# A change to a kernel

A Trainium2 kernel in raw Bass for eight cores. Each change is traced through the code before it is run; then its result is given, and at the end why.

## The inputs

From the reference program:

~~~python
D_MODEL = 2048
BATCH = 1
SEQ = 8192
DEPTH = 2
MEM_LEN = 256
HEAD_DIM = 128
N_MIX_HEADS = D_MODEL // HEAD_DIM
MEM_HEADS = 4
MEM_W = MEM_HEADS * HEAD_DIM
ATTN_GROUPS = ((128, 1), (512, 4), (2048, 16))
ATTN_HEADS = N_MIX_HEADS - MEM_HEADS
HEADS_PER_GROUP = ATTN_HEADS // len(ATTN_GROUPS)
ATTN_W = ATTN_HEADS * HEAD_DIM
ATTN_OUT_W = HEADS_PER_GROUP * HEAD_DIM
BLK = 128
SGU_GROUPS = ATTN_HEADS
SGU_GROUP_DIM = HEAD_DIM
SGU_W = SGU_GROUPS * SGU_GROUP_DIM
SGU_CHUNK = 128
ROT_DIM = HEAD_DIM // 4
ROPE_THETA = 500000.0
FFN_HIDDEN = ((8 * D_MODEL // 3 + 255) // 256) * 256
NORM_EPS = 1e-6
LN_EPS = 1e-5
NEG_INF = -1e30
kernel_name = 'hybrid_dilated_attn_gmlp_memory_trunk'
def setup_inputs(seed: int = 0) -> dict:
    key = jax.random.key(seed)
    ks = jax.random.split(key, 24)
    n_a = (DEPTH + 1) // 2
    n_b = DEPTH // 2
    def dense(k, shape, fan_in):
        return jax.random.normal(k, shape, jnp.float32) * (fan_in ** -0.5)
    def gain(k, shape):
        return 1.0 + 0.02 * jax.random.normal(k, shape, jnp.float32)
    def small(k, shape):
        return 0.02 * jax.random.normal(k, shape, jnp.float32)
    x = jax.random.normal(ks[0], (BATCH, SEQ, D_MODEL), jnp.float32)
    mem = jax.random.normal(ks[1], (BATCH, MEM_LEN, D_MODEL), jnp.float32)
    offset = jax.random.randint(ks[2], (BATCH, 1), 0, 4096, dtype=jnp.int32)
    positions = offset + jnp.arange(SEQ, dtype=jnp.int32)[None, :]
    return {
        'x': x,
        'mem': mem,
        'positions': positions,
        'mix_norm': gain(ks[3], (DEPTH, D_MODEL)),
        'mem_norm': gain(ks[4], (DEPTH, D_MODEL)),
        'w_mem_kv': dense(ks[5], (DEPTH, D_MODEL, 2 * MEM_W), D_MODEL),
        'ffn_norm': gain(ks[6], (DEPTH, D_MODEL)),
        'w_gate': dense(ks[7], (DEPTH, D_MODEL, FFN_HIDDEN), D_MODEL),
        'w_up': dense(ks[8], (DEPTH, D_MODEL, FFN_HIDDEN), D_MODEL),
        'w_down': dense(ks[9], (DEPTH, FFN_HIDDEN, D_MODEL), FFN_HIDDEN),
        'attn_w_in': dense(ks[10], (n_a, D_MODEL, 3 * ATTN_W + MEM_W), D_MODEL),
        'attn_w_out': dense(ks[11], (n_a, ATTN_OUT_W + MEM_W, D_MODEL), ATTN_OUT_W + MEM_W),
        'sgu_w_in': dense(ks[12], (n_b, D_MODEL, 2 * SGU_W + MEM_W), D_MODEL),
        'sgu_ln_g': gain(ks[13], (n_b, SGU_W)),
        'sgu_ln_b': small(ks[14], (n_b, SGU_W)),
        'sgu_w_spatial': dense(ks[15], (n_b, SGU_GROUPS, SGU_CHUNK, SGU_CHUNK), SGU_CHUNK),
        'sgu_b_spatial': gain(ks[16], (n_b, SGU_GROUPS, SGU_CHUNK)),
        'sgu_w_out': dense(ks[17], (n_b, SGU_W + MEM_W, D_MODEL), SGU_W + MEM_W),
        'final_norm': gain(ks[18], (D_MODEL,)),
    }
~~~

## The kernel

This version passes the check below. Parts that the changes do not touch are left out, as marked.

~~~python
import heapq
import numpy as np
import concourse.bass as bass
import concourse.mybir as mybir
from contextlib import ExitStack
from concourse.bass_utils import run_bass_kernel_spmd
F32 = mybir.dt.float32
BF16 = mybir.dt.bfloat16
F16 = mybir.dt.float16
I32 = mybir.dt.int32
AF = mybir.ActivationFunctionType
ALU = mybir.AluOpType
NCORES = 8
TOK = 1024
DM = 2048
# ... lines 16 to 19 left out
KB = 1024
# ... lines 21 to 23 left out
class Op:
    __slots__ = ("eng", "ins", "wr", "dur", "deps", "raw", "prio", "slot", "cnt", "pos", "start",
                 "end", "cons", "after", "follow", "nd", "lat", "tbl", "waits", "sig", "clk", "ready", "land")
class Prog:
# ... lines 28 to 80 left out
        o.after = list(after)
# ... lines 82 to 160 left out
    def sync(self):
        know = {e: {} for e in ENGS}
        for o in self.glob:
# ... lines 164 to 166 left out
            for d, raw in o.deps.items():
# ... lines 168 to 179 left out
            for key, (val, d) in need.items():
                implied = False
                for key2, (val2, d2) in need.items():
                    if key2 != key and d2.clk.get(key, 0) >= val:
# ... lines 184 to 239 left out
class Buf:
    def __init__(self, nc, name, off, nbytes, dt, parts=128, arena=None):
        self.off, self.nbytes = off, nbytes
        self.es = 2 if dt in (BF16, F16) else 4
# ... lines 244 to 253 left out
    def r(self, lo=0, hi=None):
        hi = self.n if hi is None else hi
        return ("S", self.off + lo * self.es, self.off + hi * self.es)
    def r3(self, nb, stride, lo, hi):
        return [("S", self.off + (b * stride + lo) * self.es, self.off + (b * stride + hi) * self.es) for b in range(nb)]
XB = [("g3", 0, 512), ("g3", 1, 512), ("g3", 2, 512), ("g3", 3, 512), ("g2", 0, 512), ("g1", 0, 128),
      ("own", 0, 512), ("own", 1, 512)]
XOFF = np.concatenate([[0], np.cumsum([16 * b[2] for b in XB])]).tolist()
W0_V = {2: (0, 1), 1: (4, 5), 0: (8, 9)}
W0_K = {2: (2, 3), 1: (6, 7), 0: (10, 11)}
W0_QM = (12, 13)
# ... lines 265 to 271 stand in the diff
BPLACE = [[(185, 7, 121, 0, 136, 17, 128), (114, 178, 185, 168, 121, 18, 136), (128, 10, 112, 0, 175, 18, 120),
           (144, 189, 128, 152, 112, 18, 175), (120, 0, 145, 11, 183, 129, 190), (113, 152, 122, 169, 129, 145, 183)],
          [(185, 9, 120, 0, 136, 17, 129), (178, 154, 185, 143, 17, 119, 136), (9, 0, 40, 126, 150, 184, 176),
           (134, 158, 10, 168, 40, 184, 150), (127, 3, 120, 176, 135, 10, 35), (154, 192, 127, 113, 120, 0, 10)]]
UPLACE = [[[(32, 39), (25, 199.46875), (161, 143), (192, 149)], [(40, 26), (32, 183), (136, 198.71875), (167, 160)],
           [(26, 18), (41, 33), (136, 199.46875), (176, 159)]],
# ... lines 278 to 280 left out
def build():
    nc = bass.Bass("TRN2", target_bir_lowering=False)
    P = Prog(nc)
    def din(name, shape, dt=F32):
        return nc.dram_tensor(name, list(shape), dt, kind="ExternalInput").ap()
    xo = din("xo", [TOK, DM])
# ... lines 287 to 293 left out
    gfin_d = din("gfin", [128, DM])
    w0 = din("w0", [26, 128, 4096])
    wo0 = din("wo0", [4, 128, 4096])
    wkv = din("wkv", [8, 128, 4096])
    w1 = din("w1", [14, 128, 4096])
    wo1 = din("wo1", [8, 128, 4096])
    wgu = din("wgu", [88, 128, 4096])
    wd = din("wd", [2, 128, NFF * DM])
    lngb_d = din("lngb", [128, 24])
    bsp_d = din("bsp", [128, 1536])
    wst_d = din("wst", [128, 1536])
# ... lines 305 to 311 stand in the diff
        return Buf(nc, name, off, nbytes, dt, arena=arena)
    arenas = [(nc.alloc_sbuf_tensor_at(f"units{i}", [128, n], F16, offset=BASE + lo), lo)
              for i, (lo, n) in enumerate(((0, 24 * KB), (112 * KB, 46 * KB + 384)))]
    def unit_arena(off):
        return arenas[off >= 112 * KB]
    xs = sb("xs", 48 * KB, 64 * KB, F32)
# ... lines 318 to 321 left out
    tabs = {b: sb(f"tab{b}", o_ * KB, 4 * KB, F32) for b, o_ in ((0, 136), (1, 140), (2, 144), (3, 148), (4, 192), (6, 54), (7, 58))}
# ... lines 323 to 333 left out
    hTq = sb("hTq", 0, 32 * KB, F16)
    Sq = [sb(f"Sq{i}", (128 + 8 * i) * KB, 8 * KB, F16) for i in range(3)]
    fring = [sb(f"fr{i}", o_ * KB, 8 * KB, F16) for i, o_ in enumerate((112, 184, 120, 192))]
    fT = [sb(f"ft{i}", o_ * KB, 8 * KB, F16) for i, o_ in enumerate((152, 160))]
    fst = [sb(f"fs{i}", 40 * KB + 4096 * i, 4096, F16) for i in range(2)]
    snap = [sb(f"snap{i}", 168 * KB + 2048 * i, 2048, F32) for i in range(6)]
    upb = [sb(f"upb{i}", 180 * KB + 1024 * i, 1024, F16) for i in range(4)]
    sgb = [sb(f"sgb{i}", 200 * KB + 1024 * i, 1024, F16) for i in range(3)]
    gfin = sb("gfin", 134 * KB, 8 * KB, F32)
    G1 = sb("G1", 152 * KB, 32 * KB, F16)
    memT1p = sb("memT1p", 160 * KB, 8 * KB, F16)
# ... lines 345 to 353 stand in the diff
    wsT = sb("wsT", 200 * KB, 3 * KB, F16)
    onesh = sb("onesh", 188 * KB, 256, F16)
    tV = [sb(f"tV{i}", o_ * KB, 4 * KB, F16) for i, o_ in enumerate((200, 184, 188))]
    tU = sb("tU", 40 * KB, 8 * KB, F16)
    snv = sb("snv", 152 * KB, 32 * KB, F32)
    snapU = [sb(f"snu{i}", (192 + 2 * i) * KB, 2 * KB, F32) for i in range(4)]
    ut = [sb(f"ut{i}", o_ * KB, KB, F16) for i, o_ in enumerate((203, 38, 39))]
    memKTs = [sb("memKT0", 180 * KB, 2048), sb("memKT1", 184 * KB, 2048, F16)]
    memVs = [sb("memV0", 182 * KB, 2048), sb("memV1", 186 * KB, 2048)]
    pts = [[sb(f"pt{l}_{i}", o_ * KB + 1024 * i, 1024) for i in range(3 - l)] for l, o_ in enumerate((192, 188))]
    rdm = sb("rdm", 190 * KB, 2048, F32)
    pm = [sb(f"pm{i}", 195 * KB + 1024 * i, 1024) for i in range(2)]
    xnA = [sb(f"xnA{i}", 192 * KB + 4096 * i, 4096, F16) for i in range(2)]
    xnB = [sb("xnB0", 44 * KB, 4096, F16), sb("xnB1", 40 * KB, 4096, F16)]
# ... lines 368 to 383 left out
    idh = sb("idh", o, 256, F16)
# ... lines 385 to 389 left out
    def bankb(b):
        return psall[:, b, :].bitcast(F16)
# ... lines 392 to 403 left out
    def kreg(k):
        return ("K", k)
# ... lines 406 to 415 left out
    def dve(f, rd, wr, n, acc=1, **kw):
        return P.op("dve", f, rd, wr, dvet(n, acc), **kw)
    def spdma(f, rd, wr, slot, mb, **kw):
        return P.op("sp", f, rd, wr, mb / 0.33, slot=slot, **kw)
    def pooldma(f, rd, wr, slot, mb, **kw):
        return P.op("pool", f, rd, wr, mb / 0.33, slot=slot, **kw)
    class Ring:
        order = (96, 104, 112, 120)
        n = 0
        bufs = {}
        gen = {}
        def load(self, src, half=False, at=None, parts=1):
# ... lines 428 to 430 left out
            key = (at, half)
            if key not in self.bufs:
                self.bufs[key] = sb(f"ring{at}_{int(half)}", at * KB, 8 * KB, F16 if half else BF16)
            self.gen[at] = self.gen.get(at, 0) + 1
            rb = self.bufs[key]
            if parts == 1:
                pooldma(lambda g: g.dma_start(out=rb.ap, in_=src), [], [rb.r()], f"w{at}", 2.1)
                return rb
            n = rb.n // parts
            return rb, [(lambda i=i: pooldma(lambda g: g.dma_start(out=rb[i * n:(i + 1) * n], in_=src[:, i * n:(i + 1) * n]), [],
# ... lines 441 to 451 left out
    def interleave(a, b):
        na, nb = len(a), len(b)
        j = 0
        for i, f in enumerate(a):
            f()
            while j < nb and (j + 1) * na <= (i + 1) * nb:
                b[j]()
                j += 1
        while j < nb:
            b[j]()
            j += 1
    dve(lambda v: v.memset(eps_ap, EPS), [], [kreg("eps")], 1)
    dve(lambda v: v.memset(ones, 1.0), [], [ON_R], 128)
    dve(lambda v: v.memset(wsrc.ap, 1.0), [], [wsrc.r()], 512)
    act(lambda a: a.activation(out=small[254:255], in_=eps_ap, func=AF.Sin), [kreg("eps")], [kreg("warm")], 1, tbl="sin")
    spdma(lambda q: q.dma_start(out=gT.ap, in_=gT_d), [], [gT.r()], "c1", 0.1)
    spdma(lambda q: q.dma_start(out=invf, in_=invf_d), [], [kreg("invf")], "c3", 0.1)
# ... lines 469 to 492 left out
        for lo, src, sc, rg in ((0, tcm, 1.0, []), (n, tang, invf[qs, 1:2], [kreg("invf")])):
# ... lines 494 to 555 left out
        def front(after=()):
# ... lines 557 to 570 left out
            def f():
                lo = k * step + base
                dst = sg[lo:lo + n]
                f_ = lambda v: v.scalar_tensor_tensor(out=dst, in0=dst, scalar=gT[g0 + k:g0 + k + 1], in1=rb[0:n], op0=ALU.mult, op1=ALU.mult)
                if own is None:
                    dve(f_, [sg.r(lo, lo + n), rb.r(0, n), gT.r()], [sg.r(lo, lo + n)], n)
                else:
                    dve(f_, [sg.r(lo, lo + n), rb.r(0, n), gT.r()], [sg.r(lo, lo + n)], n)
# ... lines 579 to 655 left out
            def f():
                b = nextbank(P0B)
                for k0 in range(0, 16, 2):
                    v_mm(b, tt, k0)
                v_out(b, tt)
# ... lines 661 to 671 left out
            def f():
                w = weights(("k", gi, u // 2), w0[W0_K[gi][u // 2]])
                b = nextbank(P0B)
                c0 = (u % 2) * 128
                for hf in range(2):
                    pe([(lambda t, k=k: t.matmul(bank(b)[:, 0:n], w[k * 256 + c0:k * 256 + c0 + 128], hb[k * n:(k + 1) * n],
                                                 start=(k == 0), stop=(k == 15))) for k in range(hf * 8, hf * 8 + 8)],
                       [w.r(), hb.r(hf * 8 * n, (hf + 1) * 8 * n)], [PB(b)], n)
                def tile(hd):
                    lo = hd * HALO + TILE0[bi] * 128
                    return KTh[lo:lo + n], [KTh.r(lo, lo + n)]
                if u == 0:
                    put.append(rotary(b, bi, 128))
                    return
                copy_rows(b, n, None, *tile(u - 1), 0, 1)
                copy_rows(b, n, 0, *tile(3), u, 1)
                put[0](u - 1, *tile(u - 1), 1)
                if u == 3:
                    put[0](3, *tile(3), 1)
# ... lines 691 to 701 left out
    def own_v(gi):
        units = []
        def unit(j):
            def f():
                ws = [weights(("v", gi, h), w0[W0_V[gi][h]]) for h in range(2)]
                b = nextbank(P0B)
                for hf in range(2):
                    pe([(lambda t, k=k, hf=hf: t.matmul(
                        bank(b), own_tile(hT[k * TOK:(k + 1) * TOK], gi, j), ws[hf][(k % 8) * 512:(k % 8 + 1) * 512],
                        start=(hf == 0 and k == 0), stop=(hf == 1 and k == 15))) for k in range(hf * 8, hf * 8 + 8)],
                       [ws[hf].r(), hT.r(hf * 8 * TOK, (hf + 1) * 8 * TOK)], [PB(b)], 512)
                lo = (gi * 8 + j) * 512
                act(lambda a: a.copy(out=Vo[lo:lo + 512], in_=bank(b)), [PB(b)], [Vo.r(lo, lo + 512)], 512)
            return f
        return [unit(j) for j in range(8)]
    def mem_units(layer, mT, KT, VT):
        units = []
        def kunit(m):
            def f():
                w = weights(("mk", layer, m // 2), wkv[layer * 4 + m // 2])
                b = nextbank(P0B)
                c0 = (m % 2) * 128
                pe([(lambda t, k=k: t.matmul(bank(b)[:, 0:256], w[k * 256 + c0:k * 256 + c0 + 128], mT[k * 256:(k + 1) * 256],
                                             start=(k == 0), stop=(k == 15))) for k in range(16)],
                   [w.r(), mT.r(0, 4096)], [PB(b)], 256)
                act(lambda a: a.copy(out=KT[m * 256:(m + 1) * 256], in_=bank(b)[:, 0:256]), [PB(b)],
                    [KT.r(m * 256, (m + 1) * 256)], 256)
            return f
        def vunit(mt):
            def f():
                ws = [weights(("mv", layer, h), wkv[layer * 4 + 2 + h]) for h in range(2)]
                b = nextbank(P0B)
                for hf in range(2):
                    pe([(lambda t, k=k, hf=hf: t.matmul(bank(b), mT[(hf * 8 + k) * 256 + mt * 128:(hf * 8 + k) * 256 + mt * 128 + 128],
                                                 ws[hf][k * 512:(k + 1) * 512], start=(hf == 0 and k == 0), stop=(hf == 1 and k == 7)))
                        for k in range(8)], [ws[hf].r(), mT.r(0, 4096)], [PB(b)], 512)
                act(lambda a: a.copy(out=VT[mt * 512:(mt + 1) * 512], in_=bank(b)), [PB(b)],
                    [VT.r(mt * 512, (mt + 1) * 512)], 512)
            return f
        return [kunit(m) for m in range(4)] + [vunit(mt) for mt in range(2)]
    def qk_units(s):
# ... lines 743 to 745 left out
        def unit(x, u, th):
            def f():
                pc, c = divmod(x * 3 + u, 2)
                w = weights(("qk", s, pc), w0[W0_S + s * 3 + pc])
                b = nextbank(OB)
                proj(b, 512, [(lambda t, k=k: t.matmul(
                    bank(b), w[k * 256 + c * 128:k * 256 + c * 128 + 128], hT[k * TOK + th * 512:k * TOK + th * 512 + 512],
                    start=(k == 0), stop=(k == 15))) for k in range(16)], [w.r()] + hT.r3(16, TOK, th * 512, th * 512 + 512))
                def tile(i):
                    row = x * 3 + i
                    lo = row * TOK
                    st = (1, 4, 8)[row // 2] if row % 2 else 16
                    m = 512 // st
                    dst = qk[lo:lo + TOK].rearrange("p (r m) -> p r m", r=st)[:, :, th * m:(th + 1) * m] if st > 1 else qk[lo + th * 512:lo + th * 512 + 512]
                    return dst, qk.r3(st, 2 * m, lo + th * m, lo + (th + 1) * m), st
                def copy(i, src, to):
                    dst, rg, st = tile(i)
                    copy_rows(b, 512, src, dst, rg, to, st)
                if u == 0:
                    put[x, th] = rotary(b, 6 + th, 96)
                    copy(2, 3, 1)
                    return
                copy(u - 1, None, 0)
                copy(2, 0, u + 1)
                put[x, th](u - 1, *tile(u - 1))
                if u == 2:
                    put[x, th](2, *tile(2))
# ... lines 773 to 780 left out
            def f():
                w = weights(("qm", m // 2), w0[W0_QM[m // 2]])
                c = m % 2
                b = nextbank(OB)
                proj(b, 512, [(lambda t, k=k: t.matmul(
                    bank(b), w[k * 256 + c * 128:k * 256 + c * 128 + 128], hT[k * TOK + th * 512:k * TOK + th * 512 + 512],
                    start=(k == 0), stop=(k == 15))) for k in range(16)], [w.r()] + hT.r3(16, TOK, th * 512, th * 512 + 512))
                lo = m * TOK + th * 512
                act(lambda a: a.copy(out=qmT[lo:lo + 512].rearrange("p (t r i) -> p t r i", t=4, i=8),
                                     in_=bank(b).rearrange("p (t i r) -> p t r i", i=8, r=16)), [PB(b)], [qmT.r(lo, lo + 512)], 512)
# ... lines 791 to 910 left out
    def attend(s):
# ... lines 912 to 923 left out
        def batch(gi, items, masks):
# ... lines 925 to 956 left out
            def pv():
                mm2 = []
                for (kv, q_ap, nq, pvs), off in zip(items, offs):
                    for (h, c0, ncl, acc_ap, den_ap) in pvs:
                        rhs = q[off + c0:off + c0 + ncl]
                        s1 = ("a", h) not in touched
# ... lines 963 to 1006 left out
    def x_load(t, after=()):
# ... lines 1008 to 1023 left out
    def add_x(b, t, j):
        xa = xs[t * DM + j * 512:t * DM + j * 512 + 512]
        xr = xs.r(t * DM + j * 512, t * DM + j * 512 + 512)
# ... lines 1027 to 1075 left out
    def quads(c):
        cs = slice(c * 128, (c + 1) * 128)
        a11, a12, a21, a22 = (quarter(th, hf)[:, :, cs] for th in range(2) for hf in range(2))
        s1, s2, s4 = (S3[i][:, :, cs] for i in range(3))
# ... lines 1080 to 1083 left out
        def tt(out, x, y_, op, rd, wr):
            dve(lambda v: v.tensor_tensor(out=out, in0=x, in1=y_, op=op), rd, wr, 1024, 2)
        tt(s1, a21, a22, ALU.add, hr(1, 0) + hr(1, 1), sr(0))
        tt(a21, a11, a21, ALU.subtract, hr(0, 0) + hr(1, 0), hr(1, 0))
        tt(s2, s1, a11, ALU.subtract, sr(0) + hr(0, 0), sr(1))
        tt(s4, a12, s2, ALU.subtract, hr(0, 1) + sr(1), sr(2))
    OUTB = (0, 1, 2, 3)
    def oproj0(t, j):
        b = nextbank(OUTB)
        mm = [(lambda t_, k=k, i=i: t_.matmul(bank(b), attnT[k * TOK + t * 128:k * TOK + t * 128 + 128],
                                              wso[j][k * 512:k * 512 + 512], start=(i == 0), stop=(i == 7)))
              for i, k in enumerate((4, 5, 6, 7, 0, 1, 2, 3))]
# ... lines 1096 to 1124 left out
    def ffn(layer, tiles_done, half_done):
        bufs = {}
# ... lines 1127 to 1129 left out
        done_ = set()
        def pump():
            prog = True
            while prog:
                prog = False
                held_ = []
                for e in list(todo_):
                    key, lo, hi, req, fn = e
                    if all(r in done_ for r in req) and not any(a < hi and lo < b for a, b in live.values()) \
# ... lines 1139 to 1141 left out
                        done_.add(key)
# ... lines 1143 to 1149 left out
        def retire(*keys):
            for k in keys:
                del live[k]
            pump()
        def rslot(p):
            return (((2, 1), (1, 2))[layer], ((3, 0), (0, 3))[layer])[p // 2 % 2][p % 2]
        def load_pair(i):
            for p in (2 * i, 2 * i + 1):
                rb = bufs[p] = fring[rslot(p)]
                pooldma(lambda g_, rb=rb, p=p: g_.dma_start(out=rb.ap, in_=wgu[layer * NFF + p]), [], [rb.r()], f"f{rslot(p)}", 2.1)
        def mem1_kv(x):
            w = memw
            def one(c):
                b = 6 + c
                so, sr = mst[x // 2][c * 256:(c + 1) * 256], mst[0].r(c * 256, (c + 1) * 256)
                if x < 2:
                    mm = [(lambda t, k=k: t.matmul(bank(b)[:, 0:256], w[k * 256 + c * 128:k * 256 + c * 128 + 128], memT1[k * 256:(k + 1) * 256],
                                                   start=(k == 0), stop=(k == 15))) for k in range(16)]
                    dst, key = mk1d[:, (2 * x + c) * 256:(2 * x + c + 1) * 256], f"mk1d{2 * x + c}"
                else:
                    mm = [(lambda t, k=k: t.matmul(bank(b)[:, 0:256], memT1[k * 256 + c * 128:k * 256 + c * 128 + 128], w[k * 256:(k + 1) * 256],
                                                   start=(k == 0), stop=(k == 15))) for k in range(16)]
                    lo = c * 512 + (x - 2) * 256
                    dst, key = mv1d[:, lo:lo + 256], f"mv1d{c}{x - 2}"
                pe(mm, [w.r(), memT1.r()], [PB(b)], 256)
                act(lambda a: a.copy(out=so, in_=bank(b)[:, 0:256]), [PB(b)], [sr], 256)
                spdma(lambda q: q.dma_start(out=dst, in_=so), [sr], [kreg(key)], f"mk{c}", 0.07)
            for c in range(2):
                one(c)
        def tsum(p):
            w, T = bufs[p], fT[p % 2]
            dve(lambda v: v.tensor_tensor(out=T[0:2048], in0=w[1024:3072], in1=w[0:2048], op=ALU.subtract),
                [w.r(0, 3072)], [T.r(0, 2048)], 2048, 2)
            dve(lambda v: v.tensor_tensor(out=T[2048:3072], in0=w[2048:3072], in1=T[0:1024], op=ALU.subtract),
                [w.r(2048, 3072), T.r(0, 1024)], [T.r(2048, 3072)], 1024, 2)
            return dve(lambda v: v.tensor_tensor(out=T[3072:4096], in0=w[3072:4096], in1=T[2048:3072], op=ALU.subtract),
                       [w.r(3072, 4096), T.r(2048, 3072)], [T.r(3072, 4096)], 1024, 2)
        def take(pool, ctr):
            ctr[0] += 1
            return pool[ctr[0] % len(pool)]
        up_i = [0]
        def groups(i):
            return ((0, 1, 2), (3, 1, 0))[i] if i < 2 else ((1, 2, 0), (2, 0, 1), (0, 1, 2))[(i - 2) % 3]
        z_i = [0]
        t_i = [0]
        anchor = []
# ... lines 1196 to 1214 stand in the diff
            def S(i):
                return (lambda k: A2[i][k * 256:(k + 1) * 256], [A2[i].r()])
            def q(b, h, W, wr, mv, first=False):
                g_, rg = mv
                pe([(lambda t, k=k: t.matmul(bank(b)[:, h * 256:(h + 1) * 256], W[:, k * 128:(k + 1) * 128], g_(k), start=(first and k == 0), stop=False,
                                             skip_group_check=True)) for k in range(4)], [wr] + rg, [PB(b)], 256)
            def t_(i):
                return T[i * 512:(i + 1) * 512], T.r(i * 512, (i + 1) * 512)
            def a():
                q(Z, 0, half(pw, 0), rgs[0], raw(0, 0), True)
                q(Z, 1, *t_(0), S(0))
                act(lambda a: a.copy(out=bank(P_).rearrange("p (a c) -> p a c", c=256), in_=bank(Z)[:, 0:256].unsqueeze(1).to_broadcast([128, 2, 256])),
                    [PB(Z)], [PB(P_)], 512)
                act(lambda a: a.copy(out=s5.ap, in_=bank(Z)[:, 256:512]), [PB(Z)], [s5.r()], 256)
            def b():
                q(P_, 1, *t_(2), S(1))
                q(P_, 0, half(pw, 1), rgs[0], raw(1, 0))
                dve(lambda v: v.tensor_tensor(out=bank(Q_)[:, 0:256], in0=bank(P_)[:, 256:512], in1=s5.ap, op=ALU.add), [PB(P_), s5.r()], [PB(Q_)], 256)
            def c():
                q(P_, 1, *t_(1), S(3))
                q(Q_, 0, half(qw, 1), rgs[1], S(2))
# ... lines 1236 to 1242 stand in the diff
            A = {(kh, h): (q4[:, kh * 4:kh * 4 + 4, h * 256:(h + 1) * 256],
                           [hq_r(hf * 8 + kh * 4 + k, th * 512 + h * 256, 256) for k in range(4)]) for kh in range(2) for h in range(2)}
            S = [(b_.ap.rearrange("p (k t) -> p k t", t=256), [b_.r()]) for b_ in a2b[f]]
            for o_, x, y_, op in ((S[0], A[0, 1], A[1, 1], ALU.add), (S[1], S[0], A[0, 0], ALU.subtract), (S[2], A[1, 0], S[1], ALU.subtract),
                                  (S[3], A[0, 0], A[0, 1], ALU.subtract)):
                dve(lambda v, o_=o_, x=x, y_=y_, op=op: v.tensor_tensor(out=o_[0], in0=x[0], in1=y_[0], op=op), x[1] + y_[1], o_[1], 1024, 2, after=[anchor[0]])
        def steps(p):
            w, T = bufs[p], fT[p % 2]
            X, Y, V = (2 * g_ + p % 2 for g_ in groups(p // 2))
            sb_ = fst[p // 2 % 2]
            def prod(b, W, blk, mv, first, last):
                f, rg = mv
                pe([(lambda t, k=k: t.matmul(bank(b), W[blk * 1024 + k * 128:blk * 1024 + k * 128 + 128], f(k),
                                             start=(first and k == 0), stop=(last and k == 7), skip_group_check=True)) for k in range(8)],
                   [W.r(blk * 1024, blk * 1024 + 1024)] + rg, [PB(b)], 512)
            def snapshot(b):
                s_ = take(snap, sn_i)
                act(lambda a: a.copy(out=s_.ap, in_=bank(b)), [PB(b)], [s_.r()], 512)
                return s_
# ... lines 1262 to 1269 left out
            def f1():
                prod(X, w, 0, hq(0, 0), True, False)
                st["s1"] = snapshot(X)
            def f2():
                prod(Y, w, 3, hq(1, 0), True, True)
                u = st["u0"] = take(upb, up_i)
                s1 = st["s1"]
                dve(lambda v: v.tensor_tensor(out=u.ap, in0=bank(Y), in1=s1.ap, op=ALU.add), [PB(Y), s1.r()], [u.r()], 512)
            def f3():
                prod(X, T, 2, sq_(1), False, False)
                st["s2"] = snapshot(X)
            def f4():
                prod(V, T, 1, hq(0, 1), True, False)
                st["s7"] = snapshot(V)
            def f5():
                prod(X, T, 0, sq_(0), False, False)
                s7 = st["g1"] = st["s7"]
                dve(lambda v: v.tensor_tensor(out=s7.ap, in0=bank(X), in1=s7.ap, op=ALU.add), [PB(X), s7.r()], [s7.r()], 512)
            def f6():
                prod(V, T, 3, hq(1, 1), False, True)
                u = take(upb, up_i)
                s2, g1 = st["s2"], st["g1"]
                dve(lambda v: v.tensor_tensor(out=u.ap, in0=bank(V), in1=s2.ap, op=ALU.add), [PB(V), s2.r()], [u.r()], 512)
                hidden(1, g1.ap, g1.r(), u)
            def f7():
                prod(X, w, 2, sq_(2), False, True)
                hidden(0, bank(X), PB(X), st["u0"])
                if p % 2:
                    stored.append(spdma(lambda q: q.dma_start(out=hid[:, :, (p - 1) * 256:(p + 1) * 256].rearrange("t p c -> p t c"),
                                                              in_=sb_.ap.rearrange("p (t c) -> p t c", t=4)), [sb_.r()],
                                        [kreg(f"hid{p - 1}"), kreg(f"hid{p}")], f"h{p // 2 % 2}", 0.55, land=4.0 if p < NFF - 4 else 9.0))
            def snap1():
                st["s1"] = snapshot(X)
            def up0():
                u = st["u0"] = take(upb, up_i)
                s1 = st["s1"]
# ... lines 1306 to 1314 stand in the diff
            X, Y, V = ((2 * g_, 2 * g_ + 1) for g_ in groups(i))
# ... lines 1316 to 1328 stand in the diff
        BS = {(n, k): sb(f"b{layer}_{n}_{k}", o_ * KB, DGROUPS[steps_[n][0]][1] * 512, F16) for n in range(6) for k, o_ in zip(BKEYS, BPLACE[layer][n])}
        due = [0.0]
        def need(n, tp, late=False):
            due[0] += 0.01
            return down0[0] + 200.0 * (4 * n + tp) + (6.0 if late and n == 0 else -100.0) + due[0]
# ... lines 1334 to 1336 left out
        def unit_want(g, tp):
# ... lines 1338 to 1345 left out
            def load():
                spdma(lambda q: q.dma_start(out=u.ap, in_=hid[tp][:, f0 * 256:(f0 + G) * 256]),
                      [kreg(f"hid{f0 + k}") for k in range(G)], [u.r(), kreg(f"unit{g}_{tp}")], f"u{tp}", G * 0.066)
            def tt(out, x, y_, op, rd, wr):
                dve(lambda v: v.tensor_tensor(out=out, in0=x, in1=y_, op=op), rd, wr, n, 2, prio=need(2 * g, tp))
            def s1():
                tt(s_[0], a21, a22, ALU.add, r[0, 1] + r[1, 1], [sr[0]])
            def s23():
                tt(s_[1], s_[0], a11, ALU.subtract, [sr[0]] + r[0, 0], [sr[1]])
                tt(a21, a11, a21, ALU.subtract, r[0, 0] + r[0, 1], r[0, 1])
            def s4():
                tt(s_[2], a12, s_[1], ALU.subtract, r[1, 0] + [sr[1]], [sr[2]])
            want(("U", g, tp), u, 0, G * 256, [("hid", f0 + G - 1)], load)
            want(("U1", g, tp), v_, 0, n, [("U", g, tp)], s1)
            want(("U2", g, tp), v_, n, 2 * n, [("U1", g, tp)], s23)
            want(("U3", g, tp), v_, 2 * n, 3 * n, [("U2", g, tp)], s4)
        def step_want(n):
            G = DGROUPS[steps_[n][0]][1]
            w_ = G * 256
            base = DGROUPS[steps_[n][0]][0] * DM + steps_[n][1] * G * 1024
            def load(key):
                o_ = base + ("B11", "B21", "B12", "B22").index(key) * w_
                b_ = BS[n, key]
                want((n, key), b_, 0, w_, [], lambda: pooldma(lambda q: q.dma_start(out=b_.ap, in_=wd[layer][:, o_:o_ + w_]),
                                                              [kreg("unit0_3")] if n == 1 else [], [b_.r()],
                                                              f"b{key}", G * 0.131))
            def sum_(x, y_, o_):
                last = o_ == "T4"
                mark = [kreg("lastsum")] if n == 5 and last else []
                x, y_, o_ = (BS[n, k] for k in (x, y_, o_))
                c = G * 64
                for i in range(4):
                    sl = slice(i * c, (i + 1) * c)
                    dve(lambda v, sl=sl: v.tensor_tensor(out=o_[sl], in0=x[sl], in1=y_[sl], op=ALU.subtract),
                        [x.r(sl.start, sl.stop), y_.r(sl.start, sl.stop)], [o_.r(sl.start, sl.stop)] + mark, c, 2, prio=need(n, 0, last))
            def t2():
                sum_("B22", "T1", "T2")
                sum_("B22", "B12", "B12")
                done_.add((n, "T3"))
# ... lines 1385 to 1390 left out
        def dsets(n, tps):
# ... lines 1392 to 1398 left out
            def A(kh, h):
                return (lambda u, k: u[0][(kh * hG + k) * 256 + h * 128:(kh * hG + k) * 256 + h * 128 + 128], lambda u: uq(u[0], G, kh, h), "U")
            def S(i):
                o_ = i * hG * 128
                return (lambda u, k: u[1][o_ + k * 128:o_ + k * 128 + 128], lambda u: [u[1].r(o_, o_ + hG * 128)], f"U{i + 1}")
            def prod(b, a_, u, key, first, last):
                f, rg, _ = a_
                w = BS[n, key]
                pe([(lambda t, k=k: t.matmul(bank(b), f(u, k), w[k * 512:(k + 1) * 512], start=(first and k == 0), stop=(last and k == hG - 1),
                                             skip_group_check=True)) for k in range(hG)], [w.r()] + rg(u), [PB(b)], 512)
            j1, j2 = 2 * jp, 2 * jp + 1
            prods = ((0, A(0, 0), "B11", True, False, 0, j1), (1, A(1, 0), "B21", True, True, 0, j1),
                     (0, S(1), "T2", False, False, 1, j1), (2, A(0, 1), "B12", True, False, 1, j2),
                     (0, S(0), "T1", False, False, 1, j2), (2, A(1, 1), "T4", False, True, 1, j1),
                     (0, S(2), "B22", False, True, 0, j2))
            for i in (0, 3, 2, 4, 6, 1, 5) if n == 0 else range(7):
                b, a_, key, first, last, dt, j = prods[i]
                for tp in tps:
# ... lines 1417 to 1421 left out
                    if tp == 3:
                        retire((n, key))
                    if jp == 1 and i in (2, 4, 5, 6):
                        retire((("U2", "U1", "U", "U3")[(2, 4, 5, 6).index(i)], g, tp))
        def fits(*bufs_):
            for b in bufs_:
                r = b.r()
                assert not any(a < r[2] and r[1] < e for a, e in live.values())
        def hold(key, buf):
            live[key] = buf.r()[1:]
# ... lines 1432 to 1443 stand in the diff
                down0[0] = P.prio + 1000.0
                for th in range(2):
                    for hf in range(2):
                        live["q", th, hf] = hTq.r((th * 2 + hf) * 4096, (th * 2 + hf + 1) * 4096)[1:]
                for j in range(3):
                    hold(("S", j), Sq[j])
                for j in range(4):
                    hold(("fr", j), fring[j])
                for j in range(2):
                    hold(("ft", j), fT[j])
                    hold(("fs", j), fst[j])
                for k, bl in (("sn", snap), ("up", upb), ("sg", sgb)):
                    for j, b in enumerate(bl):
                        hold((k, j), b)
                done_.add(("hid", DGROUPS[0][1] - 1))
# ... lines 1459 to 1461 left out
            if i == NPAIR - 1:
                break
            if i == 0:
                a_, b_, c_, d_ = (steps(q) for q in range(4))
                todo = [a_[0], b_[0], a_[1], b_[1], c_[9], d_[9], c_[10], d_[10]] + [f[j] for j in range(2, 7) for f in (a_, b_)]
            elif i == 1:
                todo = [f[j] for j in (7, 8, 2, 3, 4, 5, 6) for f in (c_, d_)]
# ... lines 1469 to 1503 stand in the diff
            retire((("q", 0, 0), ("q", 0, 1), ("S", 1), ("q", 1, 0), ("S", 0), ("q", 1, 1), ("S", 2))[i])
            if i == 5:
                retire(("ft", 0), ("ft", 1))
        retire(("fr", rslot(NFF - 2)), ("fr", rslot(NFF - 1)), ("fs", (NPAIR - 1) % 2))
        retire(*[("sn", i) for i in range(6)], *[("up", i) for i in range(4)], *[("sg", i) for i in range(3)])
        for g in range(3):
            done_.add(("hid", sum(DGROUPS[g]) - 1))
        pump()
        for n, (g, jp) in enumerate(steps_):
# ... lines 1513 to 1535 left out
    def done0(tp, fits):
        if tp in (1, 2):
            at = (32, 192)[tp - 1]
            fits(sb("", at * KB, 8 * KB, F16, unit_arena(at * KB)))
# ... lines 1540 to 1544 left out
    def blocks_v(cb):
        w0_, w1_ = wv[cb]
        def raw(w, c):
            return (lambda k: w[k * 512 + c * 256:k * 512 + c * 256 + 256], w.ap.rearrange("p (k c) -> p k c", c=512)[:, :, c * 256:c * 256 + 256],
                    [w.r(k * 512 + c * 256, k * 512 + c * 256 + 256) for k in range(8)])
        def t_(i):
            return (lambda k: tV[i][k * 256:(k + 1) * 256], tV[i].ap.rearrange("p (k c) -> p k c", c=256), [tV[i].r()])
        return {"B11": raw(w0_, 0), "B12": raw(w0_, 1), "B21": raw(w1_, 0), "B22": raw(w1_, 1), "T1": t_(0), "T2": t_(1), "T4": t_(2)}
    def sums_v(B):
        for o_, x, y_ in (("T1", "B12", "B11"), ("T2", "B22", "T1"), ("B12", "B22", "B12"), ("T4", "B21", "T2")):
            dve(lambda v, o_=o_, x=x, y_=y_: v.tensor_tensor(out=B[o_][1], in0=B[x][1], in1=B[y_][1], op=ALU.subtract),
                B[x][2] + B[y_][2], B[o_][2], 2048, 2)
# ... lines 1557 to 1559 left out
        t0, st = ts[0], ts[1] - ts[0]
        ap = G1.ap.rearrange("p (t r) -> p t r", r=2048)[:, t0:t0 + st + 1:st, lo:lo + n]
        return ap, [G1.r(t * 2048 + lo, t * 2048 + lo + n) for t in ts]
    def v_unit(cb, B, pair):
        X, Y = vset[0] % 4, 4 + vset[0] % 2
        V = Y
        vset[0] += 1
        st = {}
        def A(hf, th):
# ... lines 1569 to 1572 left out
        def prod(b, a_, key, first, last):
            f, rg = a_
            w, _, wr = B[key]
            for i, t in enumerate(pair):
                pe([(lambda e, k=k, i=i, t=t: e.matmul(bank(b)[:, i * 256:(i + 1) * 256], f(k, t), w(k), start=(first and i == 0 and k == 0),
                                             stop=(last and i == 1 and k == 7), skip_group_check=True)) for k in range(8)],
                   wr + rg, [PB(b)], 256)
        def snapshot(b):
            i = sv_i[0] % 4
            sv_i[0] += 1
            ap = snv.ap.rearrange("p (t r) -> p t r", r=1024)[:, 2 * i:2 * i + 2, 768:1024]
            rg = [snv.r(t * 1024 + 768, (t + 1) * 1024) for t in (2 * i, 2 * i + 1)]
            act(lambda a: a.copy(out=ap, in_=two(bank(b))), [PB(b)], rg, 512)
            return ap, rg
# ... lines 1587 to 1597 left out
        def add(dst, a_, a_r, s_):
            dve(lambda v: v.tensor_tensor(out=dst[0], in0=a_, in1=s_[0], op=ALU.add), a_r + s_[1], dst[1], 512)
            gelu(dst, dst[0], dst[1])
        def f1():
            prod(X, A(0, 0), "B11", True, False)
            st["s1"] = snapshot(X)
        def f2():
            prod(Y, A(1, 0), "B21", True, True)
            add(fin(0, 0), two(bank(Y)), [PB(Y)], st["s1"])
        def f3():
            prod(X, S(1), "T2", False, False)
            st["s2"] = snapshot(X)
        def f4():
            prod(V, A(0, 1), "B12", True, False)
            st["s7"] = snapshot(V)
        def f5():
            prod(X, S(0), "T1", False, False)
            g1 = snapshot(X)
            add(fin(1, 1), g1[0], g1[1], st["s7"])
        def f6():
# ... lines 1618 to 1620 left out
        def f7():
# ... lines 1622 to 1630 left out
    def v_units(cb):
        B = blocks_v(cb)
# ... lines 1633 to 1690 left out
    def tsum_u(w):
        T = tU
# ... lines 1693 to 1697 left out
    def piece_u(w, rows, gated):
        T = tU
        o_ = pb_i[0] % 4
        X, Y, V = ((0, 1, 2), (3, 0, 1), (2, 3, 0), (1, 2, 3))[o_]
        pb_i[0] += 1
        st = {}
        def A(hf, th):
# ... lines 1705 to 1707 left out
        def prod(b, W, blk, mv, first, last):
            f, rg = mv
# ... lines 1710 to 1714 left out
        def snapshot(b):
            s_ = snapU[su_i[0] % 4]
            su_i[0] += 1
            act(lambda a: a.copy(out=s_.ap, in_=bank(b)), [PB(b)], [s_.r()], 512)
            return s_
# ... lines 1720 to 1757 left out
    def mem_pair(ms):
        for th in range(2):
            for m in ms:
                ap, rg = g_row(12 + m, th)
# ... lines 1762 to 1823 left out
    def scale_g(t, lo, n):
        xa, xr = xs[t * DM + lo:t * DM + lo + n], xs.r(t * DM + lo, t * DM + lo + n)
        P.op("pool", lambda g: g.tensor_tensor(out=xa, in0=xa, in1=gfin[lo:lo + n], op=ALU.mult), [xr, gfin.r(lo, lo + n), kreg("lastsum")], [xr], n * 2.2e-3 + 0.2)
    def done1(tp, fits):
        for t in (2 * tp + 1, 2 * tp):
            rs, rs_r = rs_of(sq_part(t, junkB[1], 1024, 2048), ea[t])
            for h in range(2):
                lo = t * DM + h * 1024
                xa, xr = xs[lo:lo + 1024], xs.r(lo, lo + 1024)
# ... lines 1833 to 1856 left out
def _cmat():
# ... lines 1858 to 1866 left out
    m1 = [by(prev, 16, 8), by(both, 16, 16), by(own, 16, 8)]
# ... lines 1868 to 1884 left out
def _prep(inp):
    f = lambda a: np.ascontiguousarray(np.asarray(a, dtype=np.float32))
    rg = lambda a, n: np.arange(a, a + n)
# ... lines 1888 to 1890 left out
    half = 16
# ... lines 1892 to 1907 left out
    pw = []
    pgu = []
    pd = []
    for l in range(2):
# ... lines 1912 to 1917 left out
        g_, u_ = np.asarray(inp["w_gate"][l], np.float32), np.asarray(inp["w_up"][l], np.float32)
# ... lines 1919 to 1929 left out
    p1 = []
# ... lines 1931 to 1935 left out
        p1.append(np.concatenate([_piece(w1, 0, 8, a), _piece(w1, 0, 8, b), _piece(w1, 1024, 8, b), _piece(w1, 1024, 8, a)], axis=1))
# ... lines 1937 to 1989 left out
~~~

## The check

Each version is built for the chip and then run in the instruction-level simulator with its race detector on. The run must end, and the outputs must be finite and agree with the reference within bounds. A version can fail by a data race, a semaphore race, a deadlock, NaN or inf, wrong values, a read of memory that it has not written, or a refusal by the build. The simulator fills memory that was never written with NaN and refuses most reads of bytes that still belong to an earlier tile.

## Change 1, to the kernel above

~~~diff
--- before.py
+++ after.py
@@ -265,7 +265,8 @@
 W0_S = 14
 NFF = FF // 128
 NPAIR = NFF // 2
-L2 = ("f1", "f2")
+L2 = ("f1", "f2", "f4")
+PARK = 3
 L2_FROM = (6, 3)
 DGROUPS = [(0, 14), (14, 16), (30, 14)]
 BKEYS = ("B11", "B21", "B12", "B22", "T1", "T2", "T4")
@@ -305,7 +306,7 @@
     y = nc.dram_tensor("y", [TOK, DM], F32, kind="ExternalOutput").ap()
     mk1d = nc.dram_tensor("mk1d", [128, 1024], F16).ap()
     mv1d = nc.dram_tensor("mv1d", [128, 1024], BF16).ap()
-    xpark = nc.dram_tensor("xpark", [128, 4 * DM], F32).ap()
+    xpark = nc.dram_tensor("xpark", [128, (8 - PARK) * DM], F32).ap()
     m1x = nc.dram_tensor("m1x", [128, 4096], F16).ap()
     hid = nc.dram_tensor("hid", [4, 128, NFF * 256], F16).ap()
     def sb(name, off, nbytes, dt=BF16, arena=None):
@@ -345,9 +346,10 @@
     memT1 = sb("memT1", 96 * KB, 8 * KB, F16)
     memw = sb("memw", 32 * KB, 8 * KB, F16)
     mst = [sb("mst", 203 * KB, 1024, F16), sb("msv", 203 * KB, 1024)]
-    a2b = {f: [sb(f"a2{f}{i}", (80 + 8 * j + 2 * i) * KB, 2 * KB, F16) for i in range(4)] for j, f in enumerate(L2)}
+    a2b = {f: [sb(f"a2{f}{i}", (72 + 8 * j + 2 * i) * KB, 2 * KB, F16) for i in range(4)] for j, f in enumerate(L2)}
     t2b = [sb(f"t2b{i}", (96 + 4 * i) * KB, 4 * KB, F16) for i in range(3)]
-    s5b = [sb(f"s5b{i}", (108 + i) * KB, KB, F32) for i in range(2)]
+    t2w = sb("t2w", 96 * KB, 8 * KB, F16)
+    s5b = [sb(f"s5b{i}", (108 + i) * KB, KB, F32) for i in range(3)]
     rsh = sb("rsh", 197 * KB, 256, F32)
     wsrc = sb("wsrc", 196 * KB, 1024)
     Btab = sb("Btab", 32 * KB, 6 * KB, F32)
@@ -1196,19 +1198,12 @@
         stored = []
         def deeper(f, ws, rgs, pq):
             P_, Q_ = pq
-            Z = 6 + z_i[0] % 2
-            s5 = s5b[z_i[0] % 2]
+            n = L2.index(f)
+            Z, s5, T = 6 + z_i[0] % 2, s5b[n], t2b[n]
             z_i[0] += 1
-            T = t2b[t_i[0] % 3]
-            t_i[0] += 1
             (pw, qw), A2 = ws, a2b[f]
             th, hf = {"f1": (0, 0), "f2": (0, 1), "f4": (1, 0)}[f]
             half = lambda w, h: w[:, h * 512:(h + 1) * 512]
-            def sums():
-                for o_, x, xr, y_, yr in ((0, half(qw, 0), rgs[1], half(pw, 0), rgs[0]), (1, half(qw, 1), rgs[1], half(qw, 0), rgs[1]),
-                                          (2, half(qw, 1), rgs[1], T[0:512], T.r(0, 512)), (3, half(pw, 1), rgs[0], T[1024:1536], T.r(1024, 1536))):
-                    to = T[o_ * 512:(o_ + 1) * 512]
-                    dve(lambda v, to=to, x=x, y_=y_: v.tensor_tensor(out=to, in0=x, in1=y_, op=ALU.subtract), [xr, yr], [T.r(o_ * 512, (o_ + 1) * 512)], 512, 2)
             def raw(kh, h):
                 return (lambda k: hTq[hq_(hf * 8 + kh * 4 + k, th * 512 + h * 256, 256)],
                         [hq_r(hf * 8 + kh * 4 + k, th * 512 + h * 256, 256) for k in range(4)])
@@ -1236,7 +1231,18 @@
                 dve(lambda v: v.tensor_tensor(out=bank(Q_)[:, 256:512], in0=bank(P_)[:, 256:512], in1=s5.ap, op=ALU.add), [PB(P_), s5.r()], [PB(Q_)], 256)
             def d():
                 q(P_, 1, *t_(3), raw(1, 1))
-            return sums, [a, b, c, d]
+            return [a, b, c, d]
+        def deep_weights(ws, T, blocks, o):
+            nb = len(blocks)
+            st = blocks[-1] - blocks[0] if nb > 1 else 1
+            rg = lambda b_, h: [b_.r(k * 1024 + h * 512, k * 1024 + (h + 1) * 512) for k in blocks]
+            half = lambda b_, h: (b_.ap.rearrange("p (b c) -> p b c", c=1024)[:, blocks[0]:blocks[-1] + 1:st, h * 512:(h + 1) * 512], rg(b_, h))
+            to = lambda i: (T.ap.rearrange("p (b c) -> p b c", c=2048)[:, o:o + nb, i * 512:(i + 1) * 512],
+                            [T.r((o + k) * 2048 + i * 512, (o + k) * 2048 + (i + 1) * 512) for k in range(nb)])
+            pw, qw = ws
+            for i, x, y_ in ((0, half(qw, 0), half(pw, 0)), (1, half(qw, 1), half(qw, 0)), (2, half(qw, 1), to(0)), (3, half(pw, 1), to(2))):
+                d = to(i)
+                dve(lambda v, d=d, x=x, y_=y_: v.tensor_tensor(out=d[0], in0=x[0], in1=y_[0], op=ALU.subtract), x[1] + y_[1], d[1], 512 * nb, 2)
         def deep_sums(f):
             th, hf = {"f1": (0, 0), "f2": (0, 1), "f4": (1, 0)}[f]
             q4 = quarter(th, hf)
@@ -1306,9 +1312,11 @@
                 dve(lambda v: v.tensor_tensor(out=u.ap, in0=bank(Y), in1=s1.ap, op=ALU.add), [PB(Y), s1.r()], [u.r()], 512)
             def p1():
                 prod(X, w, 0, hq(0, 0), True, False)
+            def snap7():
+                st["s7"] = snapshot(V)
             def p2():
                 prod(Y, w, 3, hq(1, 0), True, True)
-            return [f1, f2, f3, f4, f5, f6, f7, snap1, up0, p1, p2]
+            return [f1, f2, f3, f4, f5, f6, f7, snap1, up0, p1, p2, snap7]
         def pair_steps(i):
             p, q = 2 * i, 2 * i + 1
             A, B = steps(p), steps(q)
@@ -1316,13 +1324,17 @@
             ws = [bufs[p], bufs[q]]
             def blk(j, src):
                 return [b_.ap[:, j * 1024:(j + 1) * 1024] for b_ in src], [b_.r(j * 1024, (j + 1) * 1024) for b_ in src]
-            s1, d1 = deeper("f1", *blk(0, ws), X)
-            s2, d2 = deeper("f2", *blk(3, ws), Y)
-            pre = [s1, s2]
-            run_ = [d1[0], d2[0], A[3], d1[1], d2[1], B[3], d1[2], d2[2], d1[3], A[7], B[7], d2[3], A[8], B[8]]
-            for j in (2, 4, 5, 6):
+            Ts = [fT[0], fT[1]]
+            d1 = deeper("f1", *blk(0, ws), X)
+            d2 = deeper("f2", *blk(3, ws), Y)
+            d4 = deeper("f4", *blk(1, Ts), V)
+            def pre():
+                deep_weights(ws, t2w, (0, 3), 0)
+                deep_weights(Ts, t2b[2], (1,), 0)
+            run_ = [d1[1], d2[1], d4[0], d1[2], d2[2], d1[3], A[7], B[7], d4[1], d2[3], A[8], B[8], d4[2], A[2], d4[3], B[2], A[11], B[11]]
+            for j in (4, 5, 6):
                 run_ += [A[j], B[j]]
-            return pre, run_
+            return pre, [d1[0], d2[0]], run_
         U = {(g, tp): (sb(f"u{layer}_{g}_{tp}", int(UPLACE[layer][g][tp][0] * KB), DGROUPS[g][1] * 512, F16, unit_arena(UPLACE[layer][g][tp][0] * KB)),
                        sb(f"v{layer}_{g}_{tp}", int(UPLACE[layer][g][tp][1] * KB), DGROUPS[g][1] * 384, F16, unit_arena(UPLACE[layer][g][tp][1] * KB))) for g in range(3) for tp in range(4)}
         steps_ = [(g, jp) for g in range(3) for jp in range(2)]
@@ -1432,12 +1444,13 @@
         for i in range(2):
             load_pair(i)
         def park(t, **kw):
-            spdma(lambda q: q.dma_start(out=xpark[:, (t - 4) * DM:(t - 3) * DM], in_=xs[t * DM:(t + 1) * DM]),
+            spdma(lambda q: q.dma_start(out=xpark[:, (t - PARK) * DM:(t - PARK + 1) * DM], in_=xs[t * DM:(t + 1) * DM]),
                   [xs.r(t * DM, (t + 1) * DM)], [kreg(f"xp{t}")], f"xs{t}", 1.05, **kw)
-        park(4)
-        park(5)
+        for t in range(PARK, 6):
+            park(t)
         tsum(0)
         tsum(1)
+        finish = lambda: None
         for i in range(NPAIR):
             p = 2 * i
             if i == NPAIR - 4:
@@ -1469,35 +1482,39 @@
             elif i < L2_FROM[layer] or i == NPAIR - 2:
                 todo = [f[j] for fs_ in [(steps(p), steps(p + 1))] for j in range(7) for f in fs_]
             else:
-                pre, todo = pair_steps(i)
-                for f in pre:
+                pre, lead, todo = pair_steps(i)
+                pre()
+                for f in lead:
                     f()
             if i == L2_FROM[layer] - 1:
                 for f in L2:
                     deep_sums(f)
+            finish()
             for f in todo[:-2]:
                 f()
             tsum(p + 2)
             anchor[:] = [tsum(p + 3)]
-            for f in todo[-2:]:
-                f()
-            if i + 2 < NPAIR:
-                load_pair(i + 2)
-            if i == 0:
-                for t in (6, 7):
-                    park(t, after=stored[:1])
-                if layer == 0:
-                    spdma(lambda q: q.dma_start(out=memT1.ap, in_=m1x), [kreg("m1x")], [memT1.r()], "m1", 0.52, after=stored[:1])
-            if layer == 0 and 1 < i < 6:
-                mem1_kv(i - 2)
-            if layer == 0 and 0 < i < 5:
-                pooldma(lambda g_, i=i: g_.dma_start(out=memw.ap, in_=wkv[3 + i]), [], [memw.r()], "mw", 2.1)
-            if i == NPAIR - 2:
-                retire(("fr", 1), ("fr", 2), ("fs", i % 2))
-            if i == NPAIR - 3:
-                for t in range(4, 8):
-                    spdma(lambda q, t=t: q.dma_start(out=xs[t * DM:(t + 1) * DM], in_=xpark[:, (t - 4) * DM:(t - 3) * DM]),
-                          [kreg(f"xp{t}")], [xs.r(t * DM, (t + 1) * DM)], f"xs{t}", 1.05)
+            def finish(i=i, p=p, todo=todo):
+                for f in todo[-2:]:
+                    f()
+                if i + 2 < NPAIR:
+                    load_pair(i + 2)
+                if i == 0:
+                    for t in (6, 7):
+                        park(t, after=stored[:1])
+                    if layer == 0:
+                        spdma(lambda q: q.dma_start(out=memT1.ap, in_=m1x), [kreg("m1x")], [memT1.r()], "m1", 0.52, after=stored[:1])
+                if layer == 0 and 1 < i < 6:
+                    mem1_kv(i - 2)
+                if layer == 0 and 0 < i < 5:
+                    pooldma(lambda g_, i=i: g_.dma_start(out=memw.ap, in_=wkv[3 + i]), [], [memw.r()], "mw", 2.1)
+                if i == NPAIR - 2:
+                    retire(("fr", 1), ("fr", 2), ("fs", i % 2))
+                if i == NPAIR - 3:
+                    for t in range(PARK, 8):
+                        spdma(lambda q, t=t: q.dma_start(out=xs[t * DM:(t + 1) * DM], in_=xpark[:, (t - PARK) * DM:(t - PARK + 1) * DM]),
+                              [kreg(f"xp{t}")], [xs.r(t * DM, (t + 1) * DM)], f"xs{t}", 1.05)
+        finish()
         for i, f in enumerate(zip(steps(NFF - 2)[:7], steps(NFF - 1)[:7])):
             f[0]()
             f[1]()
~~~

### Trace

1. Hunks in order.
- `L2` gains `"f4"`; `PARK = 3` is new.
- `xpark` grows from 4 to 5 tiles of 2048 floats.
- `a2b` base moves from 80 to 72 KB and has three sets (72..96 KB). `t2w` is new at 96..104 KB. `s5b` has three buffers (108..111 KB).
- `deeper` loses `sums` and picks `Z`, `s5` and `T` by call and by `f`.
- `deep_weights` is new: four DVE subtractions into `t2w` or `t2b[2]`.
- `steps` gains `snap7` at index 11.
- `pair_steps` adds `d4` on V and returns `pre`, two lead steps and the rest.
- `park` indices use `PARK`; the loop covers tiles 3, 4, 5.
- The tail of each iteration becomes `finish`, which runs in the next iteration after `pre()` and the leads. It holds the last two steps, `load_pair`, parks, `memT1` load, `mem1_kv`, `memw` load, retire and restores.

2. Parking. `xs` starts at 48 KB with 8 KB per tile, so tile 3 is 72..80 KB, exactly `a2bf1`. Tile 3 goes to `xpark` column (3-3)*2048 and tile 7 to 4*2048..5*2048, inside 5*2048. The restore loop uses the same indices. Sets f2 and f4 lie at 80..88 and 88..96, tiles 4 and 5, both parked. This closes.

3. Weight layout. With `blocks=(0, 3)`, `st` is 3 and the slice is 0:4:3, two blocks. `to(i)` covers `o:o+nb` of two 2048-element halves: block 0 in `t2w[0:2048]`, block 3 in `t2w[2048:4096]`. In bytes these are 96..100 and 100..104 KB, the addresses of `t2b[0]` and `t2b[1]`. `deeper` reads `T = t2b[n]`, so f1 and f2 read through other names than the writer's. For f4, `deep_weights(Ts, t2b[2], (1,), 0)` views 2048 elements as b=1, slice 1:2:1, and writes under the name that is read. Whether a read through a second `sb` tensor over bytes written through the first is accepted depends on how the simulator assigns ownership; the check refuses bytes "that still belong to an earlier tile". The `unit_arena` machinery puts buffers of different shapes in one tensor, and neither `t2w` nor `t2b` passes `arena`. The body of `Buf` is left out. This stays open and points to a refusal.

4. Arithmetic of the four sums. The old code wrote 0 = q0-p0, 1 = q1-q0, 2 = q1-T0, 3 = p1-T2. The new tuple `(0, half(qw, 0), half(pw, 0)), (1, half(qw, 1), half(qw, 0)), (2, half(qw, 1), to(0)), (3, half(pw, 1), to(2))` gives the same values. Closed.

5. PSUM in the leads. For i=6, (6-2)%3=1 gives groups (2,0,1): X is banks 4,5, Y is 0,1, V is 2,3. For i=5, groups are (1,2,0): X 2,3, Y 4,5, V 0,1. Do leads of i=6 clobber anything the delayed f7 of i=5 needs? f7 uses bank X, 2 and 3. `d1[0]` writes 4, whose f2 evacuation is emitted already; `d2[0]` writes 0, whose f6 evacuation comes in `todo[:-2]`. V of i=6, banks 2 and 3, is touched first by `d4[0]`, after `finish()`. No overlap. Z takes 6, 7, 6, then 7, 6, 7; step `a` reads Z out to `P_` and `s5` before it is done, and `s5b[n]` is private per `f`.

6. Weight ring under the delay. Iteration i calls `finish` of i-1, which calls `load_pair(i+1)`, and only afterwards `tsum(p+2)`, which needs pair i+1. The old pair i-1 in those slots is last read by f7 at the head of the same `finish`. `tsum(p+2)` overwrites `fT[0]` while f7 of pair i is pending, but f7 reads `w` block 2 only. This order holds.

7. Last trips. NFF is 5632/128 = 44 and NPAIR 22. At i=20, `finish` of 19 restores tiles 3 to 7; i=20 takes the plain branch, so `a2b` is dead after i=19. At i=21 the loop breaks and the `finish()` after it performs the work of i=20. Region order keeps the restores behind the reads.

8. Small transfers in layer 0. `memT1` is at `96 * KB`, 8 KB, F16; it is loaded once, in `finish` of i=0. Its readers are `mem1_kv(i - 2)` under `1 < i < 6`, so i=2, 3, 4, 5. The same bytes are `t2w`. Does the last reader come before the first `t2w` write? Layer 0 has `L2_FROM` 6. Sequence of calls:
- i=5: `finish()` runs the i=4 body, thus `mem1_kv(2)`. Then a new `finish` for i=5 is defined and not called.
- i=6: `6 < 6` does not hold, so the else branch runs `pre, lead, todo = pair_steps(i)` and `pre()`. `deep_weights(ws, t2w, (0, 3), 0)` writes 96..104 KB in full.
- i=6, later: `finish()` runs the i=5 body, and `1 < 5 < 6` calls `mem1_kv(3)`.
`mem1_kv(3)` has x=3, the else arm, with `memT1[k * 256 + c * 128:...]` as stationary operand for both c and `[w.r(), memT1.r()]` as its reads. In the old order the call stood at the end of iteration 5, ahead of any sums at i=6.

9. Could the scheduler still put that read ahead? Dependencies come from the order of `P.op` calls and from byte ranges such as `("S", off, ...)`. The `t2w` writes come first in that order, so the PE read becomes a read-after-write on them and waits. No reload of `memT1` stands between. So this is no race: on every schedule the matmuls read 8 KB holding weight differences written as `t2w`, under the name `memT1`. If this were let through, `mv1d` columns lo = 256 and 768 would hold finite garbage, giving wrong values in layer 1's memory values.

10. Weighing. The overwrite in step 8 is certain. It is a read of bytes that now belong to another tile, which the simulator refuses when met. The aliasing in step 3, if refused, gives the same class slightly earlier, at the lead of i=6. Wrong values would follow only if ownership were not tracked for these tensors. The forecast is a refused read at pair 6 of layer 0.

Verdict before the run: it reads memory that it has not written, or goes out of bounds (chance of passing: 4 in 100).

### Result

The version read memory that it had not written, or went out of bounds.

~~~text
RuntimeError: Attempt to read data for sbuf tensor t2b0_116 (id: 79) accessed memory that's potentially conflicting with
  - t2w_119 (line 246, 
~~~

## Trying a fix

Step 3 left this open: `deeper` reads f1's sums through `t2b0`, although `deep_weights` wrote those bytes as `t2w`; the message is cut after `line 246`. The repair reads them through `t2w`. Step 8's late `memT1` read, the same slip, moves ahead of `pre()`.

~~~diff
--- before.py
+++ after.py
@@ -1200,5 +1200,6 @@
             P_, Q_ = pq
             n = L2.index(f)
-            Z, s5, T = 6 + z_i[0] % 2, s5b[n], t2b[n]
+            Z, s5 = 6 + z_i[0] % 2, s5b[n]
+            T, t0 = (t2w, n * 2048) if n < 2 else (t2b[2], 0)
             z_i[0] += 1
             (pw, qw), A2 = ws, a2b[f]
@@ -1215,5 +1216,5 @@
                                              skip_group_check=True)) for k in range(4)], [wr] + rg, [PB(b)], 256)
             def t_(i):
-                return T[i * 512:(i + 1) * 512], T.r(i * 512, (i + 1) * 512)
+                return T[t0 + i * 512:t0 + (i + 1) * 512], T.r(t0 + i * 512, t0 + (i + 1) * 512)
             def a():
                 q(Z, 0, half(pw, 0), rgs[0], raw(0, 0), True)
@@ -1495,4 +1496,6 @@
             tsum(p + 2)
             anchor[:] = [tsum(p + 3)]
+            if layer == 0 and 1 < i < 6:
+                mem1_kv(i - 2)
             def finish(i=i, p=p, todo=todo):
                 for f in todo[-2:]:
@@ -1505,6 +1508,4 @@
                     if layer == 0:
                         spdma(lambda q: q.dma_start(out=memT1.ap, in_=m1x), [kreg("m1x")], [memT1.r()], "m1", 0.52, after=stored[:1])
-                if layer == 0 and 1 < i < 6:
-                    mem1_kv(i - 2)
                 if layer == 0 and 0 < i < 5:
                     pooldma(lambda g_, i=i: g_.dma_start(out=memw.ap, in_=wkv[3 + i]), [], [memw.r()], "mw", 2.1)
~~~

Both deep products now read `t2w` at offsets 0 and 2048, where `deep_weights` put blocks 0 and 3; f4 keeps `t2b[2]`. `mem1_kv(3)` is emitted at the end of pair 5, after `finish` of pair 4 loaded its `memw` and before `t2w` is written. Banks 6 and 7 were released by pair 1's `finish`. The remaining risk is a fault hidden behind the refusal, such as accuracy with a third deep product or an ordering in left-out lines. Chance of passing: 82 in 100.

The patched version passed the check.

The run confirms both edits together: reading through `t2w` and emitting `mem1_kv` before `finish`. Neither was run alone, and the patched version was not run on a chip. The memory overwrite is cured; the deferral of `mem1_kv` is given up. Step 8's read is not "the same slip": its bytes held other values, while f1's held the wanted sums. The first two `t2b` tensors have no printed reader left; whether they could go rests on the left-out lines.

## Why change 1 failed

The rule, from the check and the message: most reads under one tensor of bytes that still belong to another are refused, even where the values are right. Before the change, `sums` wrote the same `T` that was read. For this pair only the checker objects: `t2w` at offsets 0 and 2048 has the addresses of `t2b[0]` and `t2b[1]`, and `r` orders accesses by address, not by name. So the patch's first edit only quiets the check, while moving `mem1_kv` removes a fault that a chip would meet.

The second rule is program order: a deferred read must precede the write that replaces its bytes. The old loop emitted `mem1_kv(3)` before pair 6's sums. Its delay would give wrong memory values on a chip too (not run).

The trace in hindsight. The verdict came from ranking a different cause first. Step 3 found the reported pair but left it open on the omitted body of `Buf`; step 10 gave the verdict to step 8's late read and kept the aliasing as a conditional, though it rightly placed it earlier. The message settles step 3. Step 8's order recounts correctly; the failing run stopped before showing it, and the patched version no longer has it.

To carry over. When a change writes scratch through a new wide tensor but still reads it through older tensors at the same addresses, check that the read goes through the tensor that was written, as in the patch, or that both are views of one allocation. When a loop tail is deferred past the next trip's writes, list every reader in that tail whose bytes those writes cover.
